# A change to a kernel

A Trainium2 kernel in Tile. Each change is traced through the code before it is run; then its result is given, and at the end why.

## The inputs

From the reference program:

~~~python
D_MODEL = 1024
BATCH = 1
SEQ = 512
DEPTH = 1
GRID_W = 64
HEAD_DIM = 64
NA_HEADS = 8
NA_WIN_H = 8
NA_WIN_W = 16
GQA_HEADS = 8
GQA_KV_HEADS = 2
Q_BLOCK = 128
ROPE_THETA = 10000.0
PEER_HEADS = 8
PEER_NKEYS = 128
PEER_EXPERTS = PEER_NKEYS * PEER_NKEYS
PEER_QDIM = 256
PEER_HALF = PEER_QDIM // 2
PEER_TOPK = 16
PEER_CHUNK = 128
EPS = 1e-6
NA_WIDTH = NA_HEADS * HEAD_DIM
GQA_Q_WIDTH = GQA_HEADS * HEAD_DIM
GQA_KV_WIDTH = GQA_KV_HEADS * HEAD_DIM
IN_SPLITS = (NA_WIDTH, NA_WIDTH, NA_WIDTH, GQA_Q_WIDTH, GQA_KV_WIDTH, GQA_KV_WIDTH, D_MODEL, D_MODEL)
IN_WIDTH = sum(IN_SPLITS)
IN_SPLIT_POINTS = tuple(int(p) for p in np.cumsum(IN_SPLITS)[:-1])
PLE_DIM = 256
D_MIX_SSD = D_MODEL
D_MIX_CONV = D_MODEL
D_MIX = D_MIX_SSD + D_MIX_CONV
SSD_HEAD_DIM = 64
SSD_HEADS = D_MIX_SSD // SSD_HEAD_DIM
SSD_GROUPS = 2
HEADS_PER_GROUP = SSD_HEADS // SSD_GROUPS
D_STATE = 64
SSD_CONV_W = 4
CHUNK = 128
SSD_CONV_DIM = D_MIX_SSD + 2 * SSD_GROUPS * D_STATE
SC_CONV_W = 3
def setup_inputs(seed=0):
    out = dict(first_inputs(seed))
    for name, value in second_inputs(seed + 1).items():
        if name != "x":
            out[name + "_2"] = value
    return out
def setup_inputs(seed=0):
    import zlib
    import numpy as np
    out = dict(_drawn_inputs(seed))
    spreads = {}
    factors = {'gqa_q_norm_g': 3.447, 'gqa_k_norm_g': 3.252, 'ssd_conv_b_2': 3.496, 'd_skip_2': 2.843}
    for name, (base, spread) in spreads.items():
        noise = np.random.default_rng([zlib.crc32(name.encode()), seed]).standard_normal(out[name].shape)
        drawn = base * np.exp(spread * noise) if base else spread * noise
        out[name] = jnp.asarray(drawn.astype(out[name].dtype))
    for name, factor in factors.items():
        out[name] = (out[name] * factor).astype(out[name].dtype)
    return out
~~~

## The kernel

This version passes the check below. Parts that the changes do not touch are left out, as marked.

~~~python
from contextlib import ExitStack
from itertools import chain
import numpy as np
import concourse.bass as bass
from concourse import mybir
from concourse.masks import make_identity
F32 = mybir.dt.float32
F32R = mybir.dt.float32r
BF16 = mybir.dt.bfloat16
I32 = mybir.dt.int32
U32 = mybir.dt.uint32
AF = mybir.ActivationFunctionType
OP = mybir.AluOpType
AX = mybir.AxisListType
P = 128
S = 512
D = 1024
NT = 4
# ... lines 19 to 31 left out
def _tables():
# ... lines 33 to 36 left out
    ac = (t % 64).astype(np.float32)[:, None] * inv
    cos = np.concatenate([np.cos(ar), np.cos(ar), np.cos(ac), np.cos(ac)], 1)
    sin = np.concatenate([-np.sin(ar), np.sin(ar), -np.sin(ac), np.sin(ac)], 1)
    rope = np.stack([np.tile(cos.T, (2, 1)), np.tile(sin.T, (2, 1))], 1)
    sw = _swap()
    bd = np.zeros((2, P, P), np.float32)
    for h in range(2):
        bd[0, 64 * h:64 * h + 64, 64 * h:64 * h + 64] = 1
        bd[1, 64 * h + np.arange(64), 64 * h + sw] = 1
# ... lines 46 to 55 stand in the diff
    cs = np.clip(c - 8, 0, 48)
    inw = (c[None, :] >= cs[:, None]) & (c[None, :] < cs[:, None] + 16)
    dc = np.clip(c[None, :] - c[:, None], -15, 15) + 15
    out = np.full((2, 64, 8, 14, 64), BIG, dtype=rpb.dtype)
    for r2 in range(2):
        for dl in range(14):
            dr = dl + 1 - r2
            g = rpb[:, dr, :][:, dc]
            out[r2, :, :, dl, :] = np.where(inw[:, None, :], g.transpose(1, 0, 2), np.asarray(BIG, rpb.dtype))
    return np.ascontiguousarray(out.reshape(P, 8, 14 * 64))
def layout(inp):
# ... lines 67 to 78 left out
    kb = w[:, 2048:2176].reshape(1024, 2, 1, 64)
    a["wkb"] = _blocks(np.broadcast_to(kb, (1024, 2, 2, 64)).reshape(1024, 256), 2)
    a["wvb"] = _blocks(w[:, 2176:2304], 1)
    a["wga"] = _blocks(w[:, 2304:3328], 8)
    a["wgb"] = _blocks(w[:, 3328:4352], 8)
    pj = np.stack([g("w_proj_a"), g("w_proj_b")])
    a["wgm"] = np.stack([_moving(w[:, 2304 + 1024 * i:3328 + 1024 * i], 512) for i in range(2)])
    a["wpm"] = np.stack([_moving(m, 512) for m in pj])
    a["wproj"] = np.ascontiguousarray(pj.reshape(2, 4, P, 8, P).transpose(3, 2, 0, 1, 4).reshape(8, P, 8, P))
# ... lines 88 to 96 stand in the diff
    a["gqk"] = np.ascontiguousarray(np.tile(np.stack([gq, gq[sw], gk, gk[sw]], 1), (2, 1)))
    a["n1"] = _col(g("norm1_g"))
    a["rows"] = np.ascontiguousarray(np.stack([g("norm2_g"), f["norm_f_g"], g("norm_pre_2"), g("norm_post_2")]))
    a["w2"] = _blocks(np.concatenate([w2[:, 0:1280], w2[:, 1296:]], 1), 50)
    a["wdt"] = np.ascontiguousarray(w2[:, 1280:1296].reshape(8, P, 16).transpose(1, 0, 2))
    a["cw"] = np.ascontiguousarray(g("ssd_conv_w_2").reshape(4, 10, P).transpose(2, 1, 0))
    a["cb"] = _col(g("ssd_conv_b_2"))
    a["scw"] = np.ascontiguousarray(g("sc_conv_w_2").reshape(3, 8, P).transpose(2, 1, 0))
    a["heads"] = np.ascontiguousarray(np.stack([g("dt_bias_2"), g("a_log_2")]))
    a["dsk"] = _col(np.repeat(g("d_skip_2"), 64))
    a["ssn"] = _col(g("ssd_norm_2"))
# ... lines 108 to 111 left out
    a["pT"] = np.ascontiguousarray(p.T.reshape(2, P, S).transpose(1, 0, 2))
    a.update(_tables())
    return a
def program(tc, a, out):
# ... lines 116 to 153 stand in the diff
        def root(ss, name, tag="hf"):
            r = sm.tile([P, 1], F32, tag=tag + "1", name="r" + name)
            V.tensor_tensor(r, ss[:, 0:1], ss[:, 1:2], op=OP.add)
            A.activation(r, r, AF.Sqrt, bias=eps, scale=1.0 / D)
            V.reciprocal(r, r)
            return r
        def transpose4(dst, src):
            b = bank("tr")
# ... lines 162 to 223 stand in the diff
            for k, h in enumerate(HALVES):
                V.tensor_tensor(xt[:, h], xt[:, h], acc[k], op=OP.add)
                V.tensor_tensor(wx[:, h], xt[:, h], row[1][:, h], op=OP.mult)
                A.activation(acc[k], xt[:, h], AF.Square, accum_out=ss[:, k, 0:1])
            for k, h in enumerate(HALVES):
                A.activation(acc[k], wx[:, h], AF.Square, accum_out=ss[:, k, 1:2])
            r = root(ss[:, :, 0], "f", "pc")
            for h in HALVES:
                V.tensor_scalar(xt[:, h], wx[:, h], r, None, op0=OP.mult)
            pre[t] = keep.tile([P, 1], F32, tag="pre", name="pre", bufs=2)
            V.tensor_tensor(pre[t], ss[:, 0, 1:2], ss[:, 1, 1:2], op=OP.add)
# ... lines 235 to 249 stand in the diff
        def halves(pw, w, bufs=2):
            if isinstance(pw, list):
                pw.append(pw.pop(0))
                pw, bufs = pw[-1]
            ww = pw.tile([P, 2] + list(w.shape[1:]), F32R, tag="ww", name="ww", bufs=bufs)
            A.copy(ww[:, 0], w)
            V.tensor_tensor(ww[:, 1], w, ww[:, 0], op=OP.subtract)
            return ww
        PARTS = ((0, 0), (0, 1), (1, 0))
        def rows(src, rhs, b, n, pw=None):
            w = wtile(src, P)
            if pw is None:
                for k in range(8):
                    ins = T.matmul(b[:, :n], w[:, k, :], rhs[:, k, :n], start=(k == 0), stop=(k == 7))
                return ins
            w = halves(pw, w)
            for k in range(8):
                for x, y in PARTS:
                    T.matmul(b[:, :n], w[:, x, k, :], rhs[:, y, k, :n], start=(k + x + y == 0), stop=(k == 7 and x == 1))
        def cols(bs, lhs, srcs, pw=None):
# ... lines 270 to 282 left out
        with pool("pa") as pa:
# ... lines 284 to 286 left out
            bd = pa.tile([P, 2, P], F32, tag="bd", name="bd")
            rope = pa.tile([P, 2, S], F32, tag="rope", name="rope")
# ... lines 289 to 293 left out
            def roped(pw, b, n, t0, gi, dst):
                raw = pw.tile([P, n], F32, tag="raw", name="raw", bufs=1)
# ... lines 296 to 309 left out
            with pool("ph") as ph:
                h0 = ph.tile([P, 8, P], F32, tag="h0", name="h0")
                hl = ph.tile([P, 2, 8, P], F32R, tag="hl", name="hl")
                with pool("p0", 2) as pw:
# ... lines 314 to 347 left out
                    for t in range(NT):
                        dg = pw.tile([P, P], F32, tag="dg", name="dg")
# ... lines 350 to 369 left out
                    bs = [bank("va", "mm" if t < 2 else "sb") for t in range(NT)]
                    for i in range(4):
                        w = halves(pw, wtile(a["wva"][0, i], 512))
                        for j in range(2):
                            k = 2 * i + j
                            for t in range(NT):
                                for x, y in PARTS:
                                    T.matmul(bs[t], hh[:, x, k, t * P:(t + 1) * P], w[:, y, j, :],
                                             start=(k + x + y == 0), stop=(k == 7 and x == 1))
                    for t in range(NT):
                        A.activation(va[:, t, :], bs[t], AF.Copy, scale=rc[:, t:t + 1])
                def mix_rest(tiles, hs):
                    n = len(tiles) * P
                    with pool("p2") as py:
                        yT = py.tile([P, 8, n], F32, tag="yT", name="yT")
                        mT = py.tile([P, 8, n], F32, tag="mT", name="mT")
# ... lines 386 to 401 stand in the diff
                                gate(u - 12, a["wgb"], gb[0])
                        def put(i, b):
                            A.copy(yT[:, i, :n], b[:, :n])
                        with pool("p2a", 2) as pw:
                            mixers(pw, tiles, hs, put, spread)
                        merge(tiles, yT, mT, gb[0])
                def mix_first(hs, hl):
# ... lines 409 to 415 stand in the diff
                        wws = [(py, 3)]
                        held = []
                        def put(i, b):
                            A.copy(yT[:, 0, i, :], b[:, :P])
                            V.tensor_tensor(yT[:, 1, i, :], b[:, :P], yT[:, 0, i, :], op=OP.subtract)
                        def product(b, lhs, k0, src, start, stop):
                            w = halves(wws, wtile(src, 512))
# ... lines 423 to 426 left out
                        def gates(u):
                            kind, half, part = u // 4, u // 2 % 2, u % 2
# ... lines 429 to 443 left out
                        mT = py.tile([P, 2, 8, P], F32R, tag="mT", name="mT")
                        for half in range(2):
# ... lines 446 to 450 left out
                            b3 = b.rearrange("p (a t) -> p a t", a=4)
                            hi, lo = (mT[:, x, 4 * half:4 * half + 4, :] for x in range(2))
                            A.copy(hi, b3)
                            V.tensor_tensor(lo, b3, hi, op=OP.subtract)
                        bs = [abank() for _ in range(2)]
# ... lines 456 to 461 left out
                def mixers(pw, tiles, hs, put, beside):
                    n, t0 = len(tiles) * P, tiles[0] * P
                    nt = len(tiles)
                    lo, hi = (6 - 2 * tiles[-1]) * 64, (14 - 2 * tiles[0]) * 64
                    qs, outs, tabs, soft, units = {}, {}, {}, {}, []
# ... lines 467 to 469 left out
                    def project(kind, c):
                        b = bank("q")
                        own = kind and nt == 1
# ... lines 473 to 476 left out
                        else:
                            A.activation(q[:, :n], b[:, :n], AF.Copy, scale=0.125)
                            for s in range(2):
                                tab = pw.tile([P, hi - lo], F32, tag="nab", name="nab", bufs=2)
# ... lines 481 to 483 left out
                    def scores(kind, c, i):
# ... lines 485 to 492 left out
                        for s in range(2):
# ... lines 494 to 499 left out
                            else:
                                V.tensor_tensor_reduce(p, b, tabs[c, s][:, (6 - 2 * t) * 64 - lo:(14 - 2 * t) * 64 - lo],
                                                       -1.0, -BIG, op0=OP.add, op1=OP.min, accum_out=mx)
                                A.activation(p, p, AF.Exp, bias=mx, scale=-1.0, accum_out=nm)
                            V.reciprocal(nm, nm)
                            if nt == 1:
                                V.tensor_scalar(p, p, nm, None, op0=OP.mult)
                            else:
                                A.activation(p, p, AF.Copy, scale=nm)
                            soft[kind, c, i, s] = p
                    def weigh(kind, c, i):
                        if i == 0:
                            outs[kind, c] = bank("y")
                        pTs = []
                        for s in range(2):
                            prob = soft[kind, c, i, s]
                            b = bank("pT")
                            for k in range(4):
                                T.transpose(b[:, k * P:(k + 1) * P], prob[:, k * P:(k + 1) * P], idn)
                            pT = pw.tile([P, 4, P], F32, tag="pT", name="pT", bufs=2)
                            A.copy(pT, b.rearrange("p (a t) -> p a t", a=4))
                            pTs.append(pT)
# ... lines 522 to 541 left out
                def merge(tiles, yT, mT, gb):
# ... lines 543 to 552 left out
                    for half in range(2):
                        bs = [bank("xo") for _ in tiles]
                        cols(bs, mT, [(i, a["wout"][half, i]) for i in range(4)])
                        for i, t in enumerate(tiles):
                            xs = xres[:, t, half * 512:(half + 1) * 512]
                            V.scalar_tensor_tensor(xs, bs[i], 0.5, xs, op0=OP.mult, op1=OP.add)
                mix_first(h0, hl)
            lp = gathering.enter_context(tc.tile_pool(name="late", bufs=1, side="right", reuse_waits="tile"))
# ... lines 561 to 570 stand in the diff
                SP.dma_start(subk, a["subk"])
                xT = pw.tile([P, 8, n], F32, tag="xT", name="xT")
                for i, t in enumerate(tiles):
                    scr = sm.tile([P, D], F32, tag="scr", name="scr", bufs=1)
                    for hf, h in enumerate(HALVES):
                        V.tensor_tensor(scr[:, h], xres[:, t, h], row[0][:, h], op=OP.mult)
                        transpose4(xT[:, 4 * hf:4 * hf + 4, i * P:(i + 1) * P], scr[:, h])
                    xn[t] = keep.tile([P, 1], F32, tag="xn", name="xn", bufs=4)
                    A.activation(scr, xres[:, t, :], AF.Square, accum_out=xn[t])
                    A.activation(xn[t], xn[t], AF.Sqrt, bias=eps, scale=1.0 / D)
                    V.reciprocal(xn[t], xn[t])
                for h0, nh, which in steps:
                    m, t0 = len(which) * P, (which[0] - tiles[0]) * P
                    q = pw.tile([P, 4, n], F32, tag="q", name="q", bufs=2)
                    for j in range(2 * nh):
                        b = bank("pq")
                        rows(a["wq"][2 * h0 + j], xT[:, :, t0:t0 + m], b, m)
                        A.copy(q[:, j, :m], b[:, :m])
                    for i, t in enumerate(which):
                        b = bank("sc", "sb")
                        for j in range(2 * nh):
                            T.matmul(b[:, j * P:(j + 1) * P], q[:, j, i * P:(i + 1) * P], subk[:, 2 * h0 + j, :],
                                     start=True, stop=True)
                        after(t, h0, nh, b[:, :2 * nh * P].rearrange("p (a n) -> p a n", n=P))
# ... lines 595 to 600 left out
            def top(pw, t, sc, h0, nh):
                nk, k0 = nh * 16, h0 * 16
# ... lines 603 to 609 left out
                left, right = v16[:, :, 0, :], v16[:, :, 1, :]
# ... lines 611 to 615 left out
                bs = pw.tile([P, 2, 16], F32, tag="bs", name="bs", bufs=1)[:, :nh]
# ... lines 617 to 619 left out
                pick = []
# ... lines 621 to 632 left out
                for s, rf in enumerate((ra, rb)):
                    oh = pw.tile([P, 2, 16, 16], BF16, tag="oh", name="oh", bufs=1)[:, :nh]
                    o2 = oh.rearrange("p h r a -> p (h r) a")
                    V.tensor_tensor(o2, rf[:, :, None].to_broadcast([P, nk, 16]),
                                    iota[:, None, :].to_broadcast([P, nk, 16]), op=OP.is_equal)
                    V.tensor_tensor(oh, oh, f16[:, :, s, None, :].to_broadcast([P, nh, 16, 16]), op=OP.mult)
                    pk = pw.tile([P, 32], F32, tag=f"pk{s}", name="pk", bufs=1)[:, :nk]
                    V.tensor_reduce(pk, o2, axis=AX.X, op=OP.add)
                    pick.append(pk)
                if h0 == 0:
                    hk_idx[t] = []
                    hk_f[t] = keep.tile([P, P], F32, tag="idxf", name="idxf", bufs=3)
# ... lines 645 to 654 stand in the diff
                ss = col("gs", nh)
# ... lines 656 to 714 stand in the diff
                top(pt, t, sc, h0, nh)
            with pool("ph") as ph:
                n = S - P
                h2 = ph.tile([P, 8, n], F32, tag="h2", name="h2")
# ... lines 719 to 749 stand in the diff
            seg = const("seg", [P, P], a["seg"], pc)
            wdt = const("wdt", [P, 8, 16], a["wdt"], pc)
            cw = const("cw", [P, 10, 4], a["cw"], pc)
            cbias = const("cb", [P, 10], a["cb"], pc)
            scw = const("scw", [P, 8, 3], a["scw"], pc)
            hd = const("hd", [P, 2, 16], a["heads"][None].to_broadcast([P, 2, 16]), pc)
# ... lines 756 to 761 stand in the diff
            V.memset(halo, 0.0)
            V.memset(halo2, 0.0)
            wd = pc.tile([P, 2, 8, 16], F32R, tag="wd", name="wd")
            A.copy(wd[:, 0], wdt)
            V.tensor_tensor(wd[:, 1], wdt, wd[:, 0], op=OP.subtract)
            def parted(dst, src):
                for hf in range(2):
                    b = bank("tr")
                    for j in range(4):
                        T.transpose(b[:, j * P:(j + 1) * P], src[:, hf * 512 + j * P:hf * 512 + (j + 1) * P], idn)
                    b3 = b.rearrange("p (a t) -> p a t", a=4)
                    hi, lo = (dst[:, x, 4 * hf:4 * hf + 4, :] for x in range(2))
                    A.copy(hi, b3)
                    V.tensor_tensor(lo, b3, hi, op=OP.subtract)
# ... lines 776 to 786 stand in the diff
                def embedded(half):
                    wpj = wtile(a["wpp"][half, 0], 512)
                    for i, t in enumerate(tiles):
                        pT = pd.tile([P, 2, P], F32, tag="raw", name="pT")
                        SP.dma_start(pT, a["pT"][:, :, t * P:(t + 1) * P])
                        b = bank("pp", "sb")
# ... lines 793 to 800 left out
                for i, t in enumerate(tiles):
                    scr = sm.tile([P, D], F32, tag="scr", name="scr", bufs=1)
                    for h in HALVES:
                        V.scalar_tensor_tensor(scr[:, h], xres[:, t, h], pre[t], row[2][:, h], op0=OP.mult, op1=OP.mult)
                    parted(hT2[:, :, :, i * P:(i + 1) * P], scr)
                xsT = pc.tile([P, 10, NG], F32, tag="xsT", name="xsT")
                for c in range(10):
                    b = bank("xbc")
                    rows(a["w2"][c], hT2, b, n, wws)
                    raw = pd.tile([P, 3 + NG], F32, tag="raw", name="raw")
                    V.tensor_copy(raw[:, 0:3], halo[:, c, :])
# ... lines 812 to 827 stand in the diff
                    for k in range(8):
                        for x, y in PARTS:
                            T.matmul(b[:, :16], hT2[:, x, k, tk], wd[:, y, k, :], start=(k + x + y == 0), stop=(k == 7 and x == 1))
                    z, dt, e, q, w, pl = (col(nm, 16) for nm in ("z", "dt", "e", "q", "w", "pl"))
                    V.tensor_tensor(z, b[:, :16], hd[:, 0, :], op=OP.add)
# ... lines 833 to 850 left out
                    at = pd.tile([P, 32], F32, tag="at", name="at")
# ... lines 852 to 857 left out
                    xd = pd.tile([P, 16, 64], F32, tag="xd", name="xd", bufs=1)
# ... lines 859 to 874 left out
                    for hf in range(2):
# ... lines 876 to 878 left out
                        for q in range(2):
# ... lines 880 to 884 left out
                            b3 = b.rearrange("p (a t) -> p a t", a=4)
# ... lines 886 to 915 left out
                    b3 = b.rearrange("p (h d) -> p h d", d=64)
                    if t == 0:
                        V.tensor_copy(st, b3)
                    else:
                        for g in range(2):
                            gr = slice(64 * g, 64 * g + 64)
                            V.tensor_tensor(st[gr], st[gr], etot[gr, 8 * g:8 * g + 8, None].to_broadcast([64, 8, 64]),
                                            op=OP.mult)
                        V.tensor_tensor(st, st, b3, op=OP.add)
                    sq = pd.tile([P, 8, P], F32, tag="m", name="sq")
                    A.activation(sq, yz, AF.Square)
                    b = sbank("sn")
                    for g in range(2):
# ... lines 929 to 935 stand in the diff
                                               op0=OP.mult, op1=OP.mult)
                    if px:
                        A.copy(yc[:, 0, 0:8, tk], ycat[:, 0:8, tk])
                        V.tensor_tensor(yc[:, 1, 0:8, tk], ycat[:, 0:8, tk], yc[:, 0, 0:8, tk], op=OP.subtract)
                for c in range(8):
                    bb = {}
                    for j in (0, 2, 3, 1):
                        bb[j] = bank("sc4", "mm" if j in (0, 3) else "sb")
                        rows(a["w2"][18 + 8 * j + c], hT2, bb[j], n, wws)
                    bh, bbm, bcm, bz = (bb[j] for j in range(4))
                    hs = pd.tile([P, NG], F32, tag="hs", name="hs")
                    A.copy(hs[:, :n], bh[:, :n])
                    v = pd.tile([P, 2 + NG], F32, tag="raw", name="v")
                    V.tensor_copy(v[:, 0:2], halo2[:, c, :])
                    V.tensor_tensor(v[:, 2:2 + n], hs[:, :n], bcm[:, :n], op=OP.mult)
                    V.tensor_copy(halo2[:, c, :], v[:, n:n + 2])
                    o = ycat[:, 8 + c, :n]
# ... lines 953 to 961 stand in the diff
                mix = pc.tile([P, 2, D], F32, tag="xsT", name="mix")
                sums = [sm.tile([P, 2], F32, tag="hf2", name="sums") for _ in tiles]
                for half in range(2):
                    if px and half:
                        A.activation(col("rt"), sums[0][:, 0:1], AF.Sqrt)
                    bs = [bank("mix") for _ in tiles]
                    order = [(m + 4) % 8 for m in range(8)]
                    cols(bs, ycat if px is None else yc, [(m, a["wo2"][half, m]) for m in order], None if px is None else wws)
# ... lines 970 to 980 left out
                for half in range(2):
                    hsl = slice(half * 512, half * 512 + 512)
                    bs = [bank("pg") for _ in tiles]
# ... lines 984 to 1009 left out
~~~

## The check

Each version is built for the chip and then run in the instruction-level simulator with its race detector on. The run must end, and the outputs must be finite and agree with the reference within bounds. A version can fail by a data race, a semaphore race, a deadlock, NaN or inf, wrong values, a read of memory that it has not written, or a refusal by the build. The simulator fills memory that was never written with NaN and refuses most reads of bytes that still belong to an earlier tile. Tile gives a tile its slot at its first write; tiles of one tag take their slots in the order in which the code first writes them, while other ready work may be reordered; a deadlock over slots is found when the kernel is built. The race detector takes semaphore waits and drains, with what follows from them, as order. Queue order serves between TensorE's matmuls and transposes, except in the row-tile case below; on another engine it does not order a compute instruction's write after an earlier compute instruction's read, whatever the distance. It also counts as data races, when nothing orders them, two engines on one PSUM bank and 32-partition quadrant, reads included; two matmuls from different row tiles of one tiling mode into one bank and quadrant; and two Pool instructions in which different Q7 cores both read or both write the same 16 partitions, the cores being counted from each operand's start partition. A wait on an engine's compute instruction covers its earlier compute instructions. Most reads of SBUF or PSUM bytes last written under another tensor's name are refused, padding included.

## Change 1, to the kernel above

~~~diff
--- before.py
+++ after.py
@@ -46,10 +46,9 @@
     i = np.arange(P)
     tri = (i[:, None] <= i[None, :]).astype(np.float32)
     seg = np.where(i[:, None] <= i[None, :], np.float32(0), np.float32(BIG)).astype(np.float32)
-    sel = np.broadcast_to(np.eye(32, dtype=np.float32), (P, 32, 32))
     c = lambda m: np.ascontiguousarray(m.astype(np.float32))
-    return {"rope": c(rope), "rowbase": c(np.arange(P)[:, None] * 16384.0), "bd": c(bd.transpose(1, 0, 2)),
-            "tri": c(tri), "seg": c(seg), "sel": c(sel),
+    return {"rope": c(rope), "bd": c(bd.transpose(1, 0, 2)),
+            "tri": c(tri), "seg": c(seg),
             "iota": c(np.broadcast_to(np.arange(16), (P, 16)))}
 def _na_bias(rpb):
     c = np.arange(64)
@@ -88,9 +87,7 @@
     a["wout"] = _moving(g("w_out"), 512)
     a["wq"] = _blocks(g("peer_w_q"), 16)
     a["subk"] = np.ascontiguousarray(g("peer_sub_keys").reshape(16, P, P).transpose(2, 0, 1))
-    a["u"] = np.ascontiguousarray(g("peer_u"))
-    a["uT"] = np.ascontiguousarray(g("peer_u").reshape(32, 512, 4, 2, P).transpose(0, 2, 4, 3, 1))
-    a["v"] = np.ascontiguousarray(g("peer_v"))
+    a["uv"] = np.ascontiguousarray(np.concatenate([g("peer_u"), g("peer_v")], 1))
     a["nab"] = _na_bias(g("na_rpb"))
     sw = _swap()
     gq, gk = g("gqa_q_norm_g"), g("gqa_k_norm_g")
@@ -116,38 +113,40 @@
     nc = tc.nc
     V, A, T, G, SP = nc.vector, nc.scalar, nc.tensor, nc.gpsimd, nc.sync
     first, rest = [0], [1, 2, 3]
-    gathered, dense = [0, 1], [2, 3]
-    tables = {}
     NG = 256
     with ExitStack() as ctx:
         cst = ctx.enter_context(tc.tile_pool(name="cst", bufs=1))
-        wp = ctx.enter_context(tc.tile_pool(name="wp", bufs=5))
+        wp = ctx.enter_context(tc.tile_pool(name="wp", bufs=4))
         gathering = ctx.enter_context(ExitStack())
-        gp = gathering.enter_context(tc.tile_pool(name="gp", bufs=9, side="right", reuse_waits="tile"))
         keep = ctx.enter_context(tc.tile_pool(name="keep", bufs=1))
         sm = ctx.enter_context(tc.tile_pool(name="sm", bufs=6))
-        ps = ctx.enter_context(tc.tile_pool(name="ps", bufs=3, space=bass.MemoryType.PSUM))
-        dram = ctx.enter_context(tc.tile_pool(name="dram", bufs=1, space=bass.MemoryType.DRAM))
-        pacc = ctx.enter_context(tc.tile_pool(name="pacc", bufs=1, space=bass.MemoryType.PSUM))
+        ps = ctx.enter_context(tc.tile_pool(name="ps", bufs=1, space=bass.MemoryType.PSUM))
         def const(name, shape, src, pool=None):
             t = (pool or cst).tile(shape, F32, tag=name, name=name)
             SP.dma_start(t, src)
             return t
+        turns, turn = {"mm": ["mm", "mm", "p0"]}, {}
         def bank(name, tag="mm"):
-            return ps.tile([P, 512], F32, tag=tag, name=name, bufs=3 if tag == "mm" else 2)
+            if tag in turns:
+                turn[tag] = turn.get(tag, -1) + 1
+                tag = turns[tag][turn[tag] % len(turns[tag])]
+            return ps.tile([P, 512], F32, tag=tag, name=name, bufs=2 if tag in ("mm", "sb") else 1)
         def wtile(src, n):
             t = wp.tile([P, 1024 // n, n], F32, tag="w", name="w")
             SP.dma_start(t, src)
             return t
         def col(name, n=1, tag=None):
             return sm.tile([P, n], F32, tag=tag or f"c{n}", name=name)
-        rowbase = const("rowbase", [P, 1], a["rowbase"])
         eps = cst.tile([P, 1], F32, tag="eps", name="eps")
         V.memset(eps, EPS)
         ones = cst.tile([P, P], F32, tag="ones", name="ones")
         V.memset(ones, 1.0)
         idn = cst.tile([P, P], F32, tag="idn", name="idn")
         make_identity(nc, idn)
+        two = cst.tile([P, 3, 64], F32, tag="two", name="two")
+        V.memset(two, 0.0)
+        V.tensor_tensor(two[:, 1, :], idn[:, 0:64], idn[:, 64:128], op=OP.add)
+        folds = [two[:, 1:3, :], two[:, 0:2, :]]
         xres = keep.tile([P, NT, D], F32, tag="xres", name="xres")
         xn, pre = {}, {}
         HALVES = [slice(0, 512), slice(512, 1024)]
@@ -162,62 +161,57 @@
             for i in range(4):
                 T.transpose(b[:, i * P:(i + 1) * P], src[:, i * P:(i + 1) * P], idn)
             A.copy(dst, b.rearrange("p (a t) -> p a t", a=4))
-        hk_idx, hk_idxT, hk_gate, hk_f, hk_flatT = {}, {}, {}, {}, {}
-        def peer_u(t, hids):
+        hk_idx, hk_gate, hk_f = {}, {}, {}
+        def peer(t, gp, grp, summed=(0, 1)):
             xnp = lp.tile([P, D], F32, tag="xnp", name="xnp")
             V.scalar_tensor_tensor(xnp, xres[:, t, :], xn[t], row[0], op0=OP.mult, op1=OP.mult)
-            act = sm.tile([P, P], F32, tag="act", name="act", bufs=2)
-            for e in range(P):
-                g = gp.tile([P, D], F32, tag="g", name="gu")
-                G.indirect_dma_start(out=g, out_offset=None, in_=a["u"],
-                                     in_offset=bass.IndirectOffsetOnAxis(ap=hk_idx[t][e], axis=0))
-                V.scalar_tensor_tensor(g, g, 1.0, xnp, op0=OP.mult, op1=OP.mult, accum_out=act[:, e:e + 1])
-                yield
-            A.activation(act, act, AF.Gelu)
-            V.tensor_tensor(act, act, hk_gate[t], op=OP.mult)
-            b = pacc.tile([P, 512], F32, tag="pk", name="hidT")
-            T.transpose(b[:, :P], act, idn)
-            hidT = sm.tile([P, 4, 32], F32, tag="hidT", name="hidT", bufs=2)
-            A.copy(hidT, b[:, :P].rearrange("p (q c) -> p q c", q=4))
-            hids += [hidT[:, :, 8 * ch:8 * ch + 8] for ch in range(4)]
-        def picks(t, hids):
-            flat = tables[t].rearrange("p (e o) -> (p e) o", o=1)
-            for ch in range(4):
-                act = sm.tile([P, 4, 8], F32, tag="pick", name="pick", bufs=8)
-                for c in range(8):
-                    for q in range(4):
-                        tok = 32 * q + 8 * ch + c
-                        G.indirect_dma_start(out=act[:, q, c:c + 1], out_offset=None, in_=flat,
-                                             in_offset=bass.IndirectOffsetOnAxis(ap=hk_flatT[t][:, tok:tok + 1], axis=0))
-                        yield
+            acc = {(i, k): ps.tile([P, 512], F32, tag=f"{'ap'[k]}{i}", name="acc") for k in summed for i in range(2)}
+            own = None
+            for e0 in range(0, P, grp):
+                gs = []
+                act = sm.tile([P, grp], F32, tag="act", name="act", bufs=4)
+                for e in range(e0, e0 + grp):
+                    g = gp.tile([P, 2, D], F32, tag="g", name="g")
+                    G.indirect_dma_start(out=g.rearrange("p a d -> p (a d)"), out_offset=None, in_=a["uv"],
+                                         in_offset=bass.IndirectOffsetOnAxis(ap=hk_idx[t][e], axis=0))
+                    V.scalar_tensor_tensor(g[:, 0, :], g[:, 0, :], 1.0, xnp, op0=OP.mult, op1=OP.mult,
+                                           accum_out=act[:, e - e0:e - e0 + 1])
+                    gs.append(g)
                 A.activation(act, act, AF.Gelu)
-                V.tensor_tensor(act, act, hk_gate[t].rearrange("p (q c) -> p q c", q=4)[:, :, 8 * ch:8 * ch + 8], op=OP.mult)
-                hids.append(act)
-        def peer_v(t, hid, side=None):
-            acc = [pacc.tile([P, 512], F32, tag=f"acc{i}", name="acc") for i in range(2)]
-            for c in range(32):
-                if c % 8 == 0:
-                    while len(hid) <= c // 8:
-                        next(side)
-                    hm_t = lp.tile([P, 8, 4, 32], F32, tag="hm", name="hm")
-                    hv = hid[c // 8].rearrange("p q c -> p c q")
-                    V.tensor_tensor(hm_t, hv[:, :, :, None].to_broadcast([P, 8, 4, 32]),
-                                    sel[:, c:c + 8, None, :].to_broadcast([P, 8, 4, 32]), op=OP.mult)
-                    if t == NT - 1 and c == 24:
-                        A.activation(col("rt"), hm_t[:, 0, 0, 0:1], AF.Sqrt, bias=eps, scale=0.0)
-                gs = []
-                for q in range(4):
-                    tok = 32 * q + c
-                    g = gp.tile([P, D], F32, tag="g", name="gv")
-                    G.indirect_dma_start(out=g, out_offset=None, in_=a["v"],
-                                         in_offset=bass.IndirectOffsetOnAxis(ap=hk_idxT[t][:, tok:tok + 1], axis=0))
-                    gs.append(g)
-                    yield
-                for half in range(2):
-                    for q in (3, 0, 1, 2):
-                        T.matmul(acc[half][32 * q:32 * q + 32, :], hm_t[:, c % 8, q, :],
-                                 gs[q][:, half * 512:(half + 1) * 512], start=(c == 0), stop=(c == 31),
-                                 tile_position=(0, 32 * q))
+                hid = sm.tile([P, grp], F32, tag="hid", name="hid", bufs=4)
+                V.tensor_tensor(hid, act, hk_gate[t][:, e0:e0 + grp], op=OP.mult)
+                dg = lp.tile([P, grp, 64], F32, tag="dg", name="dg", bufs=3)
+                V.tensor_tensor(dg, two[:, 1:2, :].to_broadcast([P, grp, 64]), hid[:, :, None].to_broadcast([P, grp, 64]), op=OP.mult)
+                for j, g in enumerate(gs):
+                    e, o = e0 + j, slice(64 * (j % 2), 64 * (j % 2) + 64)
+                    if j % 2 == 0:
+                        continue
+                    for k in summed:
+                        for jj in (j - 1, j):
+                            o = slice(64 * (jj % 2), 64 * (jj % 2) + 64)
+                            for i in range(2):
+                                r = slice(64 * i, 64 * i + 64)
+                                T.matmul(acc[i, k][o, :], dg[r, jj, :], gs[jj][r, 1, HALVES[k]], start=(e < 2), stop=(e >= P - 2),
+                                         tile_position=(64 * i, 64 * (jj % 2)), skip_group_check=True)
+                if len(summed) == 1:
+                    k = 1 - summed[0]
+                    for j, g in enumerate(gs):
+                        if own is None:
+                            own = gp.tile([P, 512], F32, tag="own", name="own", bufs=1)
+                            V.tensor_scalar(own, g[:, 1, HALVES[k]], hid[:, 0:1], None, op0=OP.mult)
+                        else:
+                            V.scalar_tensor_tensor(own, g[:, 1, HALVES[k]], hid[:, j:j + 1], own, op0=OP.mult, op1=OP.add)
+            if t == NT - 1:
+                A.activation(col("rt"), act[:, 0:1], AF.Sqrt, bias=eps, scale=0.0)
+            parts = gp.tile([P, 2, D], F32, tag="g", name="parts")
+            out = {1 - summed[0]: own}
+            for k in summed:
+                for i in range(2):
+                    (A.copy if i else V.tensor_copy)(parts[:, i, HALVES[k]], acc[i, k])
+                out[k] = bank("fold", "sb")
+                for i in range(2):
+                    T.matmul(out[k], folds[i].rearrange("p a b -> p (a b)"), parts[:, i, HALVES[k]], start=(i == 0), stop=(i == 1))
+            acc = [out[0], out[1]]
             xt = xres[:, t, :]
             wx = lp.tile([P, D], F32, tag="xnp", name="wx")
             ss = sm.tile([P, 2, 2], F32, tag="pc2", name="ssf")
@@ -235,15 +229,6 @@
             V.tensor_scalar(pre[t], pre[t], r, r, op0=OP.mult, op1=OP.mult)
             A.activation(pre[t], pre[t], AF.Sqrt, bias=eps, scale=1.0 / D)
             V.reciprocal(pre[t], pre[t])
-        def run(main, side=(), rates=(1.0,)):
-            side, due = iter(side), 0.0
-            for i, _ in enumerate(main):
-                due += rates[min(i // 64, len(rates) - 1)]
-                while due >= 1:
-                    next(side, None)
-                    due -= 1
-            for _ in side:
-                pass
         row = []
         def pool(name, bufs=1, side=None):
             return tc.tile_pool(name=name, bufs=bufs, side=side, reuse_waits="tile")
@@ -386,16 +371,11 @@
                         gb = []
                         def gate(i, w, dst):
                             b = bank("ga")
-                            last = rows(w[i], hs, b, n)
+                            rows(w[i], hs, b, n)
                             A.activation(dst[:, i, :], b[:, :n], AF.Tanh, scale=0.5)
-                            return last
                         def spread(u):
                             if u < 8:
-                                last = gate(u, a["wga"], mT)
-                                if u == 5:
-                                    with tc.issue_after(last.ins):
-                                        lists(0)
-                                    run(peer_v(0, hids[0]))
+                                gate(u, a["wga"], mT)
                             if 12 <= u < 20:
                                 if not gb:
                                     gb.append(pa.tile([P, 8, n], F32, tag="kv", name="gb"))
@@ -409,7 +389,7 @@
                     used = [0]
                     def abank():
                         used[0] += 1
-                        return pacc.tile([P, 512], F32, tag=("pk", "acc0", "acc1")[used[0] % 3], name="mf")
+                        return ps.tile([P, 512], F32, tag=("p1", "a0", "a1")[used[0] % 3], name="mf")
                     with pool("p2") as py:
                         yT = py.tile([P, 2, 8, P], F32R, tag="yT", name="yT")
                         sg = py.tile([P, 2, D], F32, tag="sg", name="sg")
@@ -561,10 +541,6 @@
             row += [const(f"row{i}", [P, D], a["rows"][i][None].to_broadcast([P, D]), lp) for i in range(2)]
             iota = lp.tile([P, 16], BF16, tag="iotab", name="iotab")
             V.tensor_copy(iota, const("iota", [P, 16], a["iota"], lp))
-            tmp = lp.tile([P, D], F32, tag="xnp", name="sel32")
-            SP.dma_start(tmp, a["sel"].rearrange("p a b -> p (a b)"))
-            sel = lp.tile([P, 32, 32], BF16, tag="sel", name="sel")
-            V.tensor_copy(sel, tmp.rearrange("p (a b) -> p a b", a=32))
             def queries(pw, tiles, steps, after, hook=None):
                 n = len(tiles) * P
                 subk = pw.tile([P, 16, P], F32, tag="subk", name="subk")
@@ -645,10 +621,9 @@
                     hk_gate[t] = keep.tile([P, P], F32, tag="gate", name="gate", bufs=3)
                 idx = hk_f[t][:, k0:k0 + nk]
                 V.scalar_tensor_tensor(idx, pick[0], 128.0, pick[1], op0=OP.mult, op1=OP.add)
-                if t in gathered:
-                    ii = keep.tile([P, nk], I32, tag=f"idx{nk}", name="idx", bufs=8 if nk == 32 else 2)
-                    V.tensor_copy(ii, idx)
-                    hk_idx[t] += [ii[:, j:j + 1] for j in range(nk)]
+                ii = keep.tile([P, nk], I32, tag=f"idx{nk}", name="idx", bufs=11 if nk == 32 else 2)
+                V.tensor_copy(ii, idx)
+                hk_idx[t] += [ii[:, j:j + 1] for j in range(nk)]
                 g3 = hk_gate[t][:, k0:k0 + nk].rearrange("p (h r) -> p h r", h=nh)
                 V.tensor_tensor(g3, bs, bs[:, :, 0:1].to_broadcast([P, nh, 16]), op=OP.subtract)
                 A.activation(bs, g3, AF.Exp)
@@ -656,59 +631,6 @@
                 V.tensor_reduce(ss, bs, axis=AX.X, op=OP.add)
                 V.reciprocal(ss, ss)
                 V.tensor_tensor(g3, bs, ss[:, :, None].to_broadcast([P, nh, 16]), op=OP.mult)
-            def lists(t):
-                b = bank("idxT", "sb")
-                T.transpose(b[:, :P], hk_f[t], idn)
-                hk_idxT[t] = keep.tile([P, P], I32, tag="idxT", name="idxT", bufs=3)
-                V.tensor_copy(hk_idxT[t], b[:, :P])
-                if t in dense:
-                    V.tensor_scalar(hk_f[t], hk_f[t], rowbase, None, op0=OP.add)
-                    b = bank("flatT", "sb")
-                    T.transpose(b[:, :P], hk_f[t], idn)
-                    T.transpose(b[:, P:2 * P], hk_gate[t], idn)
-                    hk_flatT[t] = keep.tile([P, P], I32, tag="flatT", name="flatT", bufs=2)
-                    V.tensor_copy(hk_flatT[t], b[:, :P])
-                    hk_gate[t] = keep.tile([P, P], F32, tag="gateT", name="gateT", bufs=2)
-                    A.copy(hk_gate[t], b[:, P:2 * P])
-            def expand(pu):
-                nd = len(dense)
-                xh = pu.tile([P, 2, 8, nd * P], F32R, tag="xh", name="xh")
-                for i, t in enumerate(dense):
-                    xnp = pu.tile([P, D], F32, tag="xd", name="xd")
-                    V.scalar_tensor_tensor(xnp, xres[:, t, :], xn[t], row[0], op0=OP.mult, op1=OP.mult)
-                    for hf in range(2):
-                        b = bank("xt", "sb")
-                        for j in range(4):
-                            T.transpose(b[:, j * P:(j + 1) * P], xnp[:, hf * 512 + j * P:hf * 512 + (j + 1) * P], idn)
-                        b3 = b.rearrange("p (a t) -> p a t", a=4)
-                        hi = xh[:, 0, 4 * hf:4 * hf + 4, i * P:(i + 1) * P]
-                        A.copy(hi, b3)
-                        V.tensor_tensor(xh[:, 1, 4 * hf:4 * hf + 4, i * P:(i + 1) * P], b3, hi, op=OP.subtract)
-                for i, t in enumerate(dense):
-                    tables[t] = dram.tile([P, 128 * P], F32, tag=f"tab{t}", name=f"tab{t}")
-                for eb in range(32):
-                    bs = [bank("ud") for _ in dense]
-                    for q in range(4):
-                        if (4 * eb + q) % 7 < 3:
-                            w = wtile(a["uT"][eb, q], 512)
-                        else:
-                            w = pu.tile([P, 2, 512], F32, tag="us", name="us", bufs=8)
-                            SP.dma_start(w, a["uT"][eb, q])
-                        ww = halves(pu, w)
-                        for j in range(2):
-                            k = 2 * q + j
-                            for i in range(nd):
-                                for x, y in ((0, 0), (1, 0), (0, 1)):
-                                    last = T.matmul(bs[i], xh[:, x, k, i * P:(i + 1) * P], ww[:, y, j, :],
-                                                    start=(k + x + y == 0), stop=(k == 7 and y == 1))
-                    if eb == 5:
-                        with tc.issue_after(last.ins):
-                            lists(1)
-                    for i, t in enumerate(dense):
-                        o = pu.tile([P, 512], F32, tag="uo", name="uo", bufs=3)
-                        A.copy(o, bs[i])
-                        SP.dma_start(tables[t][:, eb * 512:(eb + 1) * 512], o)
-            hids = {t: [] for t in range(NT)}
             def ranked(pt, t, h0, nh, b):
                 sc = pt.tile([P, 4, P], F32, tag="sc", name="sc", bufs=2)
                 A.activation(sc[:, :2 * nh, :], b, AF.Copy, scale=xn[t])
@@ -719,31 +641,30 @@
                 for k in range(8):
                     SP.dma_start(h2[:, k, :], a["xT"][:, k, P:])
                     V.scalar_tensor_tensor(h2[:, k, :], h2[:, k, :], n1[:, k:k + 1], rstd[:, P:], op0=OP.mult, op1=OP.mult)
-                with pool("p3") as pw:
+                with pool("pr") as pr, pool("p3") as pw:
                     steps = [(h0, nh, first) for h0, nh in ((0, 1), (1, 1), (2, 2), (4, 2), (6, 2))]
-                    queries(pw, first, steps, lambda *x: ranked(ph, *x))
-                run(peer_u(0, hids[0]))
-                mix_rest(rest, h2)
+                    queries(pw, first, steps, lambda *x: ranked(pr, *x))
+                turns["mm"] = ["mm", "mm", "p0", "p1"]
+                with pool("gp0", 6, side="right") as gp:
+                    peer(0, gp, 2, (0,))
+                    mix_rest(rest, h2)
         with pool("p4") as pw:
-            sc2 = {t: pw.tile([P, 16, P], F32, tag=f"sc{t}", name=f"sc{t}") for t in dense}
+            late = rest[1:]
+            sc2 = {t: pw.tile([P, 16, P], F32, tag=f"sc{t}", name=f"sc{t}") for t in late}
             def after(t, h0, nh, b):
-                if t in dense:
+                if t in late:
                     A.activation(sc2[t][:, 2 * h0:2 * (h0 + nh), :], b, AF.Copy, scale=xn[t])
                     return
                 ranked(pw, t, h0, nh, b)
-                if h0 + nh == 8:
-                    run(peer_u(t, hids[t]))
             with pool("p5") as pq:
-                queries(pq, [1] + dense, [(0, 2, [1])] + [(h, 2, [1] + dense) for h in (2, 4, 6)] + [(0, 2, dense)], after)
-            with pool("pu") as pu:
-                expand(pu)
-                for t in dense:
-                    for part in range(4):
-                        top(pw, t, sc2[t][:, 4 * part:4 * part + 4, :], 2 * part, 2)
-                    lists(t)
-            with tc.manual_schedule(engines={mybir.EngineType.Pool}):
-                side = chain(*(picks(t, hids[t]) for t in dense))
-                run(chain(*(peer_v(t, hids[t], side) for t in (1, 2, 3))), side, (0, 0.5, 1.3, 1.4, 0.6))
+                queries(pq, rest, [(0, 2, [1])] + [(h, 2, rest) for h in (2, 4, 6)] + [(0, 2, late)], after)
+            turns["mm"] = ["mm"]
+            gp = gathering.enter_context(pool("gp", 6, side="right"))
+            peer(1, gp, 2)
+            for t in late:
+                for part in range(4):
+                    top(pw, t, sc2[t][:, 4 * part:4 * part + 4, :], 2 * part, 2)
+                peer(t, gp, 2)
         with tc.tile_pool(name="pc", bufs=1) as pc, tc.tile_pool(name="pd", bufs=2) as pd:
             row += [const(f"row{i}", [P, D], a["rows"][i][None].to_broadcast([P, D]), pc) for i in (2, 3)]
             tri = const("tri", [P, P], a["tri"], pc)
@@ -756,6 +677,8 @@
             dsk = const("dsk", [P, 8], a["dsk"], pc)
             ssn = const("ssn", [P, 8], a["ssn"], pc)
             A.activation(hd[:, 1, :], hd[:, 1, :], AF.Exp)
+            for half in (cw, cbias, ssn):
+                V.tensor_scalar(half, half, 0.5, None, op0=OP.mult)
             st = pc.tile([P, 8, 64], F32, tag="st", name="st")
             halo = pc.tile([P, 10, 3], F32, tag="halo", name="halo")
             halo2 = pc.tile([P, 8, 2], F32, tag="halo2", name="halo2")
@@ -776,11 +699,12 @@
             def block_c(tiles, px=None):
                 n = len(tiles) * P
                 last = tiles[-1] == NT - 1
-                tags = ["pk", "acc0", "acc1"] if last else ["pk"]
+                tags = ["p1", "a0", "a1"] if last else ["sb"]
+                turns["mm"] = ["mm", "mm", "p0"] if last else ["mm"]
                 used = [0]
                 def sbank(name):
                     used[0] += 1
-                    return pacc.tile([P, 512], F32, tag=tags[used[0] % len(tags)], name=name)
+                    return bank(name, tags[used[0] % len(tags)])
                 wws = [(pc, 2), (pc, 2)] + ([(px, 1)] if px else [])
                 yc = px and px.tile([P, 2, 16, NG], F32R, tag="yc", name="yc")
                 pp = px and px.tile([P, len(tiles), D], F32, tag="pp", name="pp")
@@ -812,16 +736,18 @@
                     A.copy(raw[:, 3:3 + n], b[:, :n])
                     V.tensor_copy(halo[:, c, :], raw[:, n:n + 3])
                     o = xsT[:, c, :n]
-                    V.tensor_scalar(o, raw[:, 0:n], cw[:, c, 0:1], None, op0=OP.mult)
+                    V.tensor_scalar(o, raw[:, 0:n], cw[:, c, 0:1], cbias[:, c:c + 1], op0=OP.mult, op1=OP.add)
                     for j in range(1, 4):
                         V.scalar_tensor_tensor(o, raw[:, j:j + n], cw[:, c, j:j + 1], o, op0=OP.mult, op1=OP.add)
-                    A.activation(o, o, AF.Silu, bias=cbias[:, c:c + 1])
+                    A.activation(raw[:, :n], o, AF.Tanh)
+                    V.scalar_tensor_tensor(o, raw[:, :n], 1.0, o, op0=OP.add, op1=OP.mult)
                 bT, cT = xsT[:, 8, :], xsT[:, 9, :]
                 ycat = pc.tile([P, 16, NG], F32, tag="ycat", name="ycat")
                 for c in range(8):
                     b = bank("z")
                     rows(a["w2"][10 + c], hT2, b, n, wws)
-                    A.activation(ycat[:, c, :n], b[:, :n], AF.Silu)
+                    A.activation(ycat[:, c, :n], b[:, :n], AF.Tanh, scale=0.5)
+                    V.scalar_tensor_tensor(ycat[:, c, :n], ycat[:, c, :n], 1.0, b[:, :n], op0=OP.add, op1=OP.mult)
                 for i, t in enumerate(tiles):
                     tk = slice(i * P, (i + 1) * P)
                     b = sbank("dt")
@@ -929,7 +855,7 @@
                         for j in range(4):
                             T.matmul(b[:, g * P:(g + 1) * P], ones, sq[:, 4 * g + j, :], start=(j == 0), stop=(j == 3))
                     rs = pd.tile([P, 2, P], F32, tag="rs", name="rs", bufs=1)
-                    A.activation(rs, b[:, :2 * P].rearrange("p (g t) -> p g t", g=2), AF.Sqrt, bias=eps, scale=1.0 / 512)
+                    A.activation(rs, b[:, :2 * P].rearrange("p (g t) -> p g t", g=2), AF.Sqrt, bias=eps, scale=0.25 / 512)
                     V.reciprocal(rs, rs)
                     for c in range(8):
                         V.scalar_tensor_tensor(ycat[:, c, tk], yz[:, c, :], ssn[:, c:c + 1], rs[:, c // 4, :],
@@ -953,9 +879,10 @@
                     V.tensor_scalar(o, v[:, 0:n], scw[:, c, 0:1], None, op0=OP.mult)
                     for j in range(1, 3):
                         V.scalar_tensor_tensor(o, v[:, j:j + n], scw[:, c, j:j + 1], o, op0=OP.mult, op1=OP.add)
-                    A.activation(hs[:, :n], bz[:, :n], AF.Silu)
+                    A.activation(hs[:, :n], bz[:, :n], AF.Tanh, scale=0.5)
                     V.tensor_tensor(o, o, bbm[:, :n], op=OP.mult)
-                    V.tensor_tensor(o, o, hs[:, :n], op=OP.mult)
+                    V.scalar_tensor_tensor(hs[:, :n], hs[:, :n], 1.0, bz[:, :n], op0=OP.add, op1=OP.mult)
+                    V.scalar_tensor_tensor(o, o, 0.5, hs[:, :n], op0=OP.mult, op1=OP.mult)
                     if px:
                         A.copy(yc[:, 0, 8 + c, :n], o)
                         V.tensor_tensor(yc[:, 1, 8 + c, :n], o, yc[:, 0, 8 + c, :n], op=OP.subtract)
~~~

### Trace

1. The diff, in order.
- Tables: `rowbase` and `sel` go. `u`, `uT`, `v` become `uv` [16384, 2048].
- Pools: `wp` 5→4; `gp`, `dram` and `pacc` go; `ps` has default bufs=1. `bank` rotates tag "mm" through `turns`. New constant `two` [P,3,64].
- `peer` replaces `peer_u`, `picks` and `peer_v`. It uses tags a0, a1, p0, p1, `g`, `own`, `dg`, `act`, `hid`.
- `run`, `lists`, `expand` and the manual Pool schedule go.
- `abank` and `sbank` move to p1/a0/a1 or sb.
- `top` writes the int32 index for every tile.
- Peer calls: `peer(0, gp, 2, (0,))` before `mix_rest`, then 1, 2, 3.
- Block C: Silu becomes Tanh forms; `cw`, `cbias`, `ssn` are halved; the Sqrt scale becomes 0.25/512.

2. PSUM total. mm has 2 banks, sb 2, and p0, p1, a0, a1 one each: 2+2+4 = 8 banks of 2 KiB, which is 16 KiB per partition. The full size fits. `sbank("dt")` passes "sb" or p1/a0/a1, none a key of `turns`, and gets 2 or 1 bufs to match the tag.

3. Does the gather row match? `g` is [P,2,1024], flattened to 2048 elements, and `uv` is concatenated on axis 1. So g[:,0] is u and g[:,1] is v. The index is `hk_idx[t][e]`, a [P,1] int32 column. For tile 0 the steps fill 16,16,32,32,32 = 128 entries. For tile 1 they are four times 32. Its step order is heads 0,2,4,6, so `if h0 == 0` resets the list first. Tiles 2 and 3 go through parts 0..3.

4. Index slots. idx16 needs 2, both from tile 0, with bufs=2. idx32 needs 3 for tile 0 and 4 each for tiles 1, 2, 3: 15 against 11. Tile 3's four reuse slots of tile 0 (3) and tile 1 (1). Both peers stand earlier in the code, so those readers can finish. `gate` and `idxf` have bufs=3; tile 3 takes tile 0's, whose peer is also past.

5. Matmul groups, grp=2. First trip e0=0: j=0 continues, j=1 sets e=1. jj=0 writes rows 0–63 and jj=1 rows 64–127, both with start true. Middle e0=64: e=65, both flags false. Last e0=126: e=127, stop true. Each start clears the quadrants it writes, per the Trainium skill's PSUM page, so the two column halves keep separate sums.

6. Do different row tiles share a bank? `tile_position=(64 * i, ...)` goes with `acc[i, k]`, and each (i,k) has its own tag. Row 0 writes a0/p0 and row 64 writes a1/p1. That is the separation the tensor engine page asks for. Operands `dg[r]` and `g[r]` both start at 64i, and the output at 64(jj%2), matching the tile position.

7. Values. `two[:,1]` has 1 at p mod 64, so dg[p,j,m] = hid[p,j] where m = p mod 64. acc[i,k][64·par+m] is the parity sum for token 64i+m. folds[0] = (delta, zero) adds rows m and m+64 into outputs 0–63. folds[1] = (zero, delta) fills 64–127. The two fold matmuls use full K into one bank with start then stop. `parts` is written at HALVES[k] for both i before it is read. For peer 0, k=1 goes to `own`: the first term uses hid[:,0:1] at j=0, later ones hid[:,j:j+1]. All 128 terms are counted once.

8. Slots inside peer. A group holds 2 `g` of 6. `act` and `hid` have 4 and `dg` 3. `parts` takes a `g` slot after the last group. Nothing in a group needs a later group. The dummy Sqrt reads the last `act`, which is live. In tile 0 the downstream code reads acc[1] = `own`, and Square is written into it: SBUF, legal.

9. Block C arithmetic. With halved weights o = x/2, and (tanh(x/2)+1)·x/2 = silu(x). `raw[:, :n]` is overwritten after the halo copy and taps have read it, an ordinary WAR. The z branch gives 2·silu(z), so `yz` is presumably doubled; its mean square is 4 times as large, scale 0.25/512 restores the root of the undoubled one, and `ssn` halved cancels the factor. eps keeps its weight. The gate: (tanh+1)·bz·0.5·o = silu(bz)·o. V takes one PSUM input each time. `ssn`, `cw` and `cbias` show no other reader in print.

10. Rotation against long-held banks: can a tile wait for the slot its own consumer keeps? In `mix_rest`, `outs[kind, c] = bank("y")` is held over i=0,1,2 while six `pT` banks are taken. The ring is mm, mm, p0, p1. If y falls on p0, the fourth following turn is p0 again, with one slot. A `pT` there would wait for y, and y for that `pT`. If y falls on mm, the second mm slot serves the others.

11. Which residue y takes depends on the banks in `project`, `roped`, the order of units and the gates at u<8 and 12≤u<20. Most of these lines are left out. One plausible count: seven banks for y and pT, one projection for kind 0, three for kind 1, kinds alternating, gates 3,3,2,0 per group. That gives steps of 13, 11, 12, 8 modulo 4, so residues 0,1,0,0, which stay on mm. Other counts would reach p0. The printed lines do not decide it, and the place stays open. In `mix_first` y serves one tile and only two `pT` follow, so the ring of three suffices.

12. Other held sets. `bank("xo")` takes three consecutive turns, at most two on mm and one on each p tag. Peer 0 keeps only a0/a1 while mix_rest uses p0/p1. Before peers 1–3, `turns["mm"] = ["mm"]` leaves p0/p1 to acc. Block C's four `sc4` banks ask for tag "mm" twice and sb twice; `mix` and `pg` take two.

13. Space. `gp0` is 6·8 + 2 = 50 KiB in place of 9·4 = 36 KiB. The table of `dg` is 3·0.5 KiB, `wp` drops 4 KiB, `sel` drops 2 KiB. The `pr` pool moves ranking scratch out of `ph`, closed before `gp0` opens. The full total cannot be formed. The second `gp` opens after `ph` has closed.

14. Weighing. Arithmetic, tile positions and flags hold by steps 5–9. The riskiest new access is the pair of row tiles accumulating at once, closed by `acc[i, k]` having a tag per i. The main remaining danger is a slot deadlock from step 10, then space. The forecast is a pass, with deadlock as the leading alternative.

Verdict before the run: it passes the check (chance of passing: 66 in 100).

### Result

The version deadlocked.

~~~text
DeadlockException: Deadlock detected!
Tile q_3655 (needed by I-3659, InstMatmult from kernel.py::248) is waiting for a slot of tag 'p1' of pool 'ps' (bufs=1); all of that tag's slots are held by y_3620.
Tile nab_3843 (needed by I-3844, InstDMACopy from kernel.py::461) is waiting for a slot of tag 'nab' (without tag= or offset=, a tile's tag is its name) of pool 'p2a' (bufs=2); all of that tag's slots are held by nab_3668, nab_3670.
Tile w_3941 (needed by I-3942, InstDMACopy from kernel.py::136) is waiting for a slot of tag 'w' (without tag= or offset=, a tile's tag is its name) of pool 'wp' (bufs=4); all of that tag's slots are held by w_3657, w_3819, w_3832, w_3888.
If the tiles on a line above must be live at the same time, raise bufs= for their tag or give some of them another tag.
  line 933, in kernel: with _tile.TileContext(nc, schedule_with_timeline_sim=True) as tc:
~~~

## Trying a fix

Step 10 found this fault, and it named the ring. Here `y_3620` fell on `p1`, and the later bank `q_3655` drew the same single slot. The `nab` and `w` lines are likely jams behind it. The repair must keep the held `y` off every tag the ring gives out: `p1` can serve `y` alone, but only for `nt > 1`, as `abank` uses it in `mix_first`.

~~~diff
--- before.py
+++ after.py
@@ -490,5 +490,5 @@
                     def weigh(kind, c, i):
                         if i == 0:
-                            outs[kind, c] = bank("y")
+                            outs[kind, c] = bank("y", "p1" if nt > 1 else "mm")
                         pTs = []
                         for s in range(2):
@@ -645,5 +645,5 @@
                     steps = [(h0, nh, first) for h0, nh in ((0, 1), (1, 1), (2, 2), (4, 2), (6, 2))]
                     queries(pw, first, steps, lambda *x: ranked(pr, *x))
-                turns["mm"] = ["mm", "mm", "p0", "p1"]
+                turns["mm"] = ["mm", "mm", "p0"]
                 with pool("gp0", 6, side="right") as gp:
                     peer(0, gp, 2, (0,))
~~~

With `p1` out of the ring, no `pT`, `q` or `ga` bank can wait for the held `y`. The three `xo` banks still get two `mm` slots and `p0`, and the PSUM total stays eight banks. The risks are two `y` tiles open at once, which one slot could not hold, and a later fault, such as space or block C's slots, that this deadlock hid. The instruction numbers suggest one `y` at a time, so a pass is likelier. Chance of passing: 67 in 100.

The patched version passed the check.

The run confirms that a `y` on `p1`, outside the ring, ends the deadlock in this check; no chip ran the patched version. It cures the fault and gives up `p1` as a ring slot and any overlap of two `y` tiles in `mix_rest`. "must keep the held `y` off every tag the ring gives out" is too strong: in `mix_first` `y` still draws `mm` or `p0`. One `y` at a time was a guess at left-out lines.

## Why change 1 failed

The rule that decides the case is Tile's, as stated with the check: tiles of one tag are first written in the order of the code, so a tile whose turn names a single-slot tag waits for that tag's holder, even with other slots free. The wait is a deadlock when the holder's last use depends in turn on the waiting tile, directly or through tiles that queue behind it; the messages and the printed lines do not name that half of the cycle. Before the change `y` shared one tag of three interchangeable slots, and any slot that came free could serve the next bank.

On a chip. The build stops while the instructions are being ordered, so no program exists and nothing reaches a chip.

On a chip. The build stops while the instructions are being ordered, so no program exists and nothing reaches a chip.

The trace in hindsight. Step 10 asked the right question, and step 11 lost it: "One plausible count: seven banks for y and pT" led to residues that "stay on mm". They were guessed, and the place was left open while the forecast became a pass. Step 10 also looked only at `pT` meeting `y` on p0; the bank that met it was `bank("q")` in `project`, on p1. The printed code already shows a long-held `y`, single-slot p0 and p1 in a ring that takes no account of lifetimes, and `pT` requests made before the last use of `y`, which called for a deadlock forecast. Space, the second danger of step 14, did not stop the patched version.

To carry over. When banks of different lifetimes are put on a rotation over single-slot tags, take the longest-held tile and check whether any request made before its last use can land on its slot, and whether that last use depends on the request or on a tile that queues behind it; leave no such residue to a plausible count.
